# A change to a kernel

A Trainium2 kernel in raw Bass. Each change is traced through the code before it is run; then its result is given, and at the end why.

## The inputs

From the reference program:

~~~python
D_MODEL = 1024
BATCH = 1
SEQ = 1024
DEPTH = 1
N_BRANCHES = 4
BRANCH_WIDTH = D_MODEL // 4
RMS_EPS = 1e-6
CONV_WIDTH = 4
GLA_HEADS = 4
GLA_DV = BRANCH_WIDTH // GLA_HEADS
GLA_DK = GLA_DV // 2
GLA_RANK = 16
GLA_GATE_NORM = 16.0
GLA_CHUNK = 64
GLA_QK_W = GLA_HEADS * GLA_DK
GLA_V_W = GLA_HEADS * GLA_DV
LRU_WIDTH = BRANCH_WIDTH
LRU_BLOCKS = 4
LRU_C = 8.0
DIFF_HEADS = 4
DIFF_DV = BRANCH_WIDTH // DIFF_HEADS
DIFF_DH = DIFF_DV // 2
DIFF_QK_W = DIFF_HEADS * 2 * DIFF_DH
DIFF_V_W = DIFF_HEADS * DIFF_DV
Q_BLOCK = 128
GDN_HEADS = 4
GDN_DK = BRANCH_WIDTH // GDN_HEADS
GDN_DV = BRANCH_WIDTH // GDN_HEADS
GDN_CHUNK = 64
GDN_QK_W = GDN_HEADS * GDN_DK
GDN_V_W = GDN_HEADS * GDN_DV
IN_SPLITS = (GLA_QK_W, GLA_QK_W, GLA_V_W, GLA_V_W, 2 * GLA_RANK,
             LRU_WIDTH, LRU_WIDTH,
             DIFF_QK_W, DIFF_QK_W, DIFF_V_W,
             2 * GDN_QK_W + GDN_V_W, GDN_V_W, 4 * GDN_HEADS)
D_IN = sum(IN_SPLITS)
MEM_LEN = 256
XATTN_HEADS = 4
TOP_K = 2
~~~

The reference program's inputs, by name, type and shape:

~~~text
x: float32 [1, 1024, 1024]
mem: float32 [1, 256, 1024]
mix_norm: float32 [1, 1024]
w_in: float32 [1, 1024, 3120]
gla_lr_up: float32 [1, 2, 16, 128]
gla_lr_bias: float32 [1, 2, 128]
gla_norm: float32 [1, 64]
lru_conv_w: float32 [1, 4, 256]
lru_conv_b: float32 [1, 256]
lru_w_a: float32 [1, 2, 4, 64, 64]
lru_b_a: float32 [1, 2, 256]
lru_w_x: float32 [1, 2, 4, 64, 64]
lru_b_x: float32 [1, 2, 256]
lru_lambda: float32 [1, 2, 256]
diff_lq1: float32 [1, 32]
diff_lk1: float32 [1, 32]
diff_lq2: float32 [1, 32]
diff_lk2: float32 [1, 32]
diff_norm: float32 [1, 64]
gdn_conv_w: float32 [1, 4, 768]
gdn_a_log: float32 [1, 2, 4]
gdn_dt_bias: float32 [1, 2, 4]
gdn_norm: float32 [1, 64]
merge_w: float32 [1, 4, 1024, 1024]
merge_b: float32 [1, 4, 1024]
branch_up: float32 [1, 4, 256, 1024]
mix_out: float32 [1, 1024, 1024]
xattn_norm: float32 [1, 1024]
mem_norm: float32 [1, 1024]
xattn_wq: float32 [1, 1024, 1024]
xattn_wkv: float32 [1, 1024, 2048]
xattn_wo: float32 [1, 1024, 1024]
moe_norm: float32 [1, 1024]
moe_w_group: float32 [1, 1024, 4]
moe_b_group: float32 [1, 4]
moe_w_expert: float32 [1, 1024, 32]
moe_b_expert: float32 [1, 32]
moe_w1: float32 [1, 32, 1024, 512]
moe_w3: float32 [1, 32, 1024, 512]
moe_w2: float32 [1, 32, 512, 1024]
final_norm: float32 [1024]
~~~

## The kernel

This version passes the check below. Parts that the changes do not touch are left out, as marked.

~~~python
import math
from contextlib import ExitStack
import concourse.bass as bass
from concourse import mybir
P = 128
T = 1024
D = 1024
KT = D // P
TT = T // P
NH = 4
WS = 256.0
GSCALE = 1 / 16
NLAND = 4
EARLY = (2, 3, 4, 5)
LATE = (0, 3)
PSCALE = 16.0
NE = 32
NG = 4
GE = NE // NG
DE = D // 2
KE = DE // P
NOV = (2 * T - 1) // P
NBLK = NE + NOV
BATCHES = ((0, 3), (3, 6), (6, 8))
# ... lines 25 to 27 left out
U32 = mybir.dt.uint32
ALU = mybir.AluOpType
ACT = mybir.ActivationFunctionType
AX = mybir.AxisListType
EPS = 1e-6
LN_EXP = "natural_log_exp_and_others"
SILU = "silu_and_others"
GQ, GK, GV, GOG, GLR = 0, 128, 256, 512, 768
LX, LG = 800, 1056
DQ, DK, DV = 1312, 1568, 1824
NQKV, NZ, NBA = 2080, 2848, 3104
C_MERGEB = 0
C_LRB = 32
C_LCW = 34
C_LCB = 42
C_LBA = 44
C_LBX = 48
C_LAM = 52
C_GCW = 56
C_MGAIN = 80
NCOLS = 88
R_GLAN, R_DIFFN, R_GDNN = 0, 64, 128
R_ALOG, R_DTB = 192, 200
R_DL = 208
R_BG, R_BE = 336, 340
NROWS = 372
class Counter:
    def __init__(self, sem, name, known):
        self.sem, self.name, self.n, self.known, self.found = sem, name, 0, known, {}
    def mark(self, *key):
        self.n += 1
        assert key not in self.found, (self.name, key)
        self.found[key] = self.n
        return self.sem, 1
    def at(self, *key):
        if self.known is None:
            return self.sem, 1
        return self.sem, self.known[self.name][key]
    def last(self):
        return self.sem, self.n
def plan_panels(A):
    panels = []
    def kview(w):
        return w.rearrange("(k p) n -> p k n", p=P)
    def add(name, parts, groups):
        nk = max(k0 + s.shape[1] for s, k0, c0 in parts)
        panels.append(dict(name=name, parts=parts, nk=nk, groups=groups))
    w_in = kview(A["w_in"])
    def fm(name, c, n=2):
        return [(name, jt, half) for jt in range(n) for half in range(2)]
    def tm(name):
        return [(name, tp) for tp in range(TT // 2)]
    def proj(name, col, groups):
        add(name, [(w_in[:, :, col:col + 256], 0, 0)], groups)
    def merge(i):
        mw = kview(A["merge_w"][i])
        up = kview(A["branch_up"][i])
        for q in range(4) if i != 3 else LATE:
            pairs = [[(kind, i, 2 * q + jt, half) for half in range(2)] for jt in range(2) for kind in ("gate", "up")]
            if (i, q) != (3, 0):
                pairs = [[pairs[2 * jt][half], pairs[2 * jt + 1][half]] for jt in range(2) for half in range(2)]
            add(f"merge{i}{q}", [(mw[:, :, q * 256:q * 256 + 256], 0, 0), (up[:, :, q * 256:q * 256 + 256], KT, 0)],
                [kind for pair in pairs for kind in pair])
            if (i, q) == (3, 0):
                add("late3", [(up[:, :, 128 * j:128 * j + 256], j - EARLY[0], 0) for j in EARLY[::2]],
                    [("up", 3, j, half) for j in EARLY for half in range(2)])
    def early(*qs):
        for q in qs:
            add(f"early{q}", [(kview(A["merge_w"][3])[:, :, q * 256:q * 256 + 256], 0, 0)],
                [("gate", 3, 2 * q + jt, half) for jt in range(2) for half in range(2)])
# ... lines 98 to 130 left out
    at = [0]
    index = {p["name"]: i for i, p in enumerate(panels)}
    def parts_of(kind):
        return 1 if kind[0] == "up" else 4
# ... lines 135 to 169 left out
    for tt in range(TT // 2):
# ... lines 171 to 227 left out
    for tt in range(TT):
        late += [("norm_tile", "x1", tt)] + [None] * 3
    late += [None] * (64 + 32 + 18 - late.count(None))
    last = 2 * NH - 1
# ... lines 232 to 244 left out
def build(nc, A, out, known):
# ... lines 246 to 256 left out
    with ExitStack() as ctx:
        def sem(name):
            return ctx.enter_context(nc.semaphore(name))
        def counter(name):
            if name not in counters:
                counters[name] = Counter(sem(name), name, known)
            return counters[name]
        SB = ctx.enter_context(nc.sbuf_tensor("arena", [P, 52992], F32))
        PS = ctx.enter_context(nc.psum_tensor("psum", [P, 8, 512], F32))
        def f32(off, *shape):
            n = 1
            for s in shape:
                n *= s
            v = SB[:, off:off + n]
            if len(shape) == 2:
                v = v.rearrange("p (a b) -> p a b", b=shape[1])
            if len(shape) == 3:
                v = v.rearrange("p (a b c) -> p a b c", b=shape[1], c=shape[2])
            return v
        def f16(off, *shape):
            n = 1
            for s in shape:
                n *= s
            v = SB[:, off:off + n // 2].bitcast(F16)
            if len(shape) == 2:
                v = v.rearrange("p (a b) -> p a b", b=shape[1])
            if len(shape) == 3:
                v = v.rearrange("p (a b c) -> p a b c", b=shape[1], c=shape[2])
            return v
        at = [0]
        def take(n):
            at[0] += n
            return at[0] - n
# ... lines 290 to 296 left out
        H = (f16(take(4096), KT, T), f16(take(4096), KT, T))
        H_OFF = at[0] - 8192
        MG_OFF = take(8192)
        merged = f32(MG_OFF, KT, T)
        YP_OFF = take(4096)
        Y = [(f16(YP_OFF + 2048 * s, 2, T), f16(YP_OFF + 2048 * s + 1024, 2, T)) for s in range(2)]
        LAND = [f32(take(512), 2, 256) for _ in range(NLAND)]
        W = [(f16(take(1280), 10, 256), f16(take(1280), 10, 256)) for _ in range(2)]
        SG_OFF = take(2048)
        SG = [f32(SG_OFF + 512 * s, 512) for s in range(4)]
        gain_row = f32(SG_OFF, D)
        BR = take(0)
        BR_N = 52992 - BR
        X = f32(BR + 8192, TT, D)
        MP = (f16(BR, KT, T), f16(BR + 4096, KT, T))
        XH = [f32(BR + 16384 + 1024 * s, D) for s in range(2)]
        SQ = f32(BR + 18432, D)
        XSQ = f32(BR + 4104, D)
        sc0 = small
        def scol(n):
            nonlocal sc0
            sc0 += n
            assert sc0 <= 3840
            return f32(sc0 - n, n)
# ... lines 321 to 328 left out
        MEMT = (f16(MG_OFF, KT, 256), f16(MG_OFF + 1024, KT, 256))
        MEM = f32(YP_OFF, 2, D)
        XK = (f16(MG_OFF + 4096, KT, 256), f16(MG_OFF + 5120, KT, 256))
        XV = (f16(MG_OFF + 6144, 2, D), f16(MG_OFF + 7168, 2, D))
        H2 = H
        XQ = MP
        XO = XQ
        XP = [f32(YP_OFF + 1024 * s, 4, 256) for s in range(2)]
        XPT = [(f16(YP_OFF + 2048 + 1024 * s, 2, 512), f16(YP_OFF + 2560 + 1024 * s, 2, 512)) for s in range(2)]
        o = BR
        LXP = SB[:, o:o + 2056].rearrange("p (a b) -> p a b", b=1028)
        LU = f32(o + 2056, 2, T)
        LG_ = f32(o + 4104, 2, T)
        LHS = f32(o + 6152, 2, T)
        LR_, LI_, LA_, LTH, LM, LXI, LH1 = (f32(o + 8200 + 1024 * j, T) for j in range(7))
        LW = f32(MG_OFF, 8, P)
        GQK = f32(BR, 2, T)
        TA, TB, TC = (f32(BR + 2048 + 1024 * j, T) for j in range(3))
        GS = f32(BR + 2048, 64)
        GUP = f32(BR + 2048 + 64, 64)
        GST = [f32(BR + 5120 + 512 * s, 512) for s in range(2)]
        GBOTH = f32(BR + 8192, TT, 512)
        GO = f32(BR + 6144, TT, 256)
        GOGT = f32(BR + 8192, TT, 256)
        GTMP = f32(BR + 8192 + 2048, TT, 256)
        QT_ = f32(BR + 12288, T)
        KTM = f32(BR + 13312, TT, P)
        GSM = f32(BR + 14336, TT, 256)
        GLRT = f32(BR + 16384, T)
        GVT = f32(BR + 17408, TT, 256)
        LRUP = scol(256)
        g_em, g_ee, g_eem, g_mid, g_end = (scol(TT) for _ in range(5))
        DQT = (f16(BR, 2, T), f16(BR + 1024, 2, T))
        DKT = (f16(BR + 2048, 2, T), f16(BR + 3072, 2, T))
        DVT = (f16(BR + 4096, TT, 256), f16(BR + 5120, TT, 256))
        DO = f32(BR + 6144, TT, 256)
        DWH = f32(BR + 10112, 1920)
        DS = [f32(BR + 12032 + 2048 * s, 2, T) for s in range(2)]
        DAT = [(f16(BR + 16128 + 1024 * s, TT, P), f16(BR + 16640 + 1024 * s, TT, P)) for s in range(2)]
        QSTACK = (f16(BR + 8192, 2, T), f16(BR + 18176, 2, T))
        KSTACK = (f16(YP_OFF, 2, T), f16(YP_OFF + 1024, 2, T))
        DTMP = f32(BR + 16128, TT, 256)
# ... lines 371 to 375 left out
        NQ = f32(BR, 2, T)
        NK = f32(BR + 2048, 2, T)
        NKT = f32(BR + 4096, TT, 256)
        NVT = f32(BR + 6144, TT, 256)
        NO = f32(BR + 8192, TT, 256)
        NS = [f32(BR + 10240 + 256 * d, 2, P) for d in range(2)]
        OFF = ((slice(64, P), slice(0, 64)), (slice(0, 64), slice(64, P)))
        UN = BR + 11776
        LQ_OFF = (UN, YP_OFF + 2048)
        LQ = [f32(o, 2048) for o in LQ_OFF]
        NLT = [[f32(o + 1024 * d, NH, P) for d in range(2)] for o in LQ_OFF]
        NQT = [[f32(o + 1024 * d + 512, NH, P) for d in range(2)] for o in LQ_OFF]
        NX, NY, NZ_ = ([f32(UN + 2048 + 1536 * d + 512 * j, NH, P) for d in range(2)] for j in range(3))
        NKE, NKD, NWK, NQD, NVN = ([f32(UN + 5120 + 1280 * d + 256 * j, 2, P) for d in range(2)] for j in range(5))
        GDIAG = [f32(UN + 5120 + 1024 * b, 32, 32) for b in range(2)]
        XZC = [f32(BR + 10752 + 512 * s, 16, 32) for s in range(2)]
        INV_OFF = (BR + 8192, BR + 2048)
        NU = [f32(o, 32, 32) for o in INV_OFF]
        NUT = [f32(o + 1024, 32, 32) for o in INV_OFF]
        RAW = [SB[:, o:o + 2056].rearrange("p (a b) -> p a b", b=1028) for o in (UN, BR + 8184)]
        RAW_OF = {"nq": RAW[0], "nk": RAW[1], "nv": RAW[0]}
        NVF = f32(UN + 2056, 2, T)
        NSQ = f32(UN + 4104, 2, T)
        NZT = f32(UN, TT, 256)
        NTMP = f32(UN + 2048, TT, 256)
        assert UN + 7680 <= 52992, UN
        NBA_ = scol(128)
# ... lines 403 to 409 left out
        SLOT_OF = (0, 2, 1, 3)
        n_las, n_bes = n_t[2], n_t[3]
        LAS = n_las.rearrange("p (d c h) -> p d c h", d=2, c=TT)
        BES = n_bes.rearrange("p (d c h) -> p d c h", d=2, c=TT)
        BETA = n_beta.rearrange("p (d c h) -> p d c h", d=2, c=TT)
        LAd = n_la.rearrange("p (d c h) -> p d c h", d=2, c=TT)
        EG = n_eg.rearrange("p (k d c h) -> p k d c h", k=3, d=2, c=TT)
        CD = n_cd.rearrange("p (d c t) -> p d c t", d=2, c=TT)
        FIN = {
# ... lines 419 to 426 left out
        YSLOT = {1: 0, 0: 1, 2: 0, 3: 1}
        XLAND = [f32(H_OFF, KT, DE), f32(H_OFF + 4096, KT, DE), f32(H_OFF + 8192, KE, D)]
        XW = [tuple(f16(H_OFF + 12288 + 4096 * m + 2048 * s, *((KT, DE) if m < 2 else (KE, D))) for s in range(2)) for m in range(3)]
        XW_LAST = tuple(f16(H_OFF + 12288 + 2048 * s, KE, D) for s in range(2))
        XR = [f32(H_OFF + 24576 + 1024 * s, D) for s in range(2)]
        GU = f32(H_OFF + 26624, DE)
        GUT = tuple(f16(H_OFF + 27136 + 256 * s, KE, P) for s in range(2))
        assert H_OFF + 27648 <= SG_OFF
        o = SG_OFF + 1024
        WR = f32(o, KT, 36)
        K_INT = f32(o + 288, 88).bitcast(I32)
        K_F = f32(o + 376, 88)
        K_DESC, K_E, K_J, K_TOK = K_F[:, 0:32], K_F[:, 32:64], K_F[:, 64:80], K_F[:, 80:88]
        GATE = f32(o + 464, 2, TT)
        SLOT = f32(o + 480, 2, TT)
        SLOTU = f32(o + 496, 2 * TT).bitcast(U32)
        IDX = f32(o + 512, NBLK).bitcast(U32)
        OVI = f32(o + 561, 17).bitcast(I32)
        f_ss, f_r = f32(o + 580, TT), f32(o + 588, TT)
        K2_INT = f32(o + 600, NBLK + 1 + P).bitcast(I32)
        K2_F = f32(o + 776, NBLK + 1 + P)
        K_BLK, K_ROW = K2_F[:, 0:NBLK + 1], K2_F[:, NBLK + 1:NBLK + 1 + P]
        XT2 = [tuple(f16(BR + 16384 + 1024 * s + 512 * q, KT, P) for q in range(2)) for s in range(2)]
        XN = [f32(H_OFF + 16384 + 1024 * tt, D) for tt in range(TT)]
        WRP = tuple(scol(18 * KT).bitcast(F16).rearrange("p (k n) -> p k n", k=KT) for q in range(2))
        ST16, ONES16 = (scol(P // 2).bitcast(F16) for _ in range(2))
        XT = [tuple(f16(BR + 1024 * s + 512 * q, KT, P) for q in range(2)) for s in range(2)]
        YB = [f32(BR + 2048 + 1024 * s, 2, 512) for s in range(2)]
        SL = f32(BR + 4096, DE)
# ... lines 456 to 458 left out
        OH = f16(o + 1056, 2, TT, NE)
        r_pr = f32(o + 1312, 2 * TT, NE)
        t_tok = f16(o + 1824, 2, TT, NE)
        T_ROW = f16(o + 2080, 2 * TT, P)
        o += 3104
        r_lg, r_g4, r_w4, r_cnt, r_nov, r_inc, r_sb = (f32(o + 32 * j, NE) for j in range(7))
        r_gm, r_gs, r_m1, r_m2, r_x, r_ex, r_wm = (f32(o + 224 + 8 * j, TT) for j in range(7))
# ... lines 466 to 472 left out
        YG = [f32(H_OFF + 8192 * k, TT, D) for k in range(2)]
        XH_OUT = [YG[0][:, tt, :] for tt in range(TT)]
        WSRC = tuple(A[n].rearrange("e (p k) n -> p e k n", p=P) for n in ("w1", "w3", "w2"))
        XH_D, YROWS = A["xhat"], A["yrows"]
        def row_of(which, tt):
            return XH[tt % 2]
        def bc(ap, *shape):
            return ap.broadcast_to(list(shape))
        def heads(ap):
            return bc(ap.unsqueeze(2), P, NH, 64)
        def over(ap, n=NH):
            return bc(ap.unsqueeze(1), P, n, P)
# ... lines 485 to 487 left out
            def wt(c0, c1, k0=0):
                return [lambda k, q=q: w[q][:, k0 + k, c0:c1] for q in range(2)]
            def act(pair, c0, c1):
                return [lambda k, q=q: pair[q][:, k, c0:c1] for q in range(2)]
# ... lines 492 to 517 left out
        N_STACK = 16
# ... lines 519 to 523 left out
        def lo_of(c):
            return (pool_lo if c in pool_chunks else vec_lo).at(c)
        def emptied(g):
            kind = kind_of[g]
            if kind[0] in ("up", "mix", "wo", "wk", "wv", "wq", "dq", "dk", "dv"):
                return counter("vec_evac").at(g)
            return counter("act_evac").at(g)
        late = [n for n, k in enumerate(kind_of) if k[:2] == ("up", 3) and k[2] in EARLY]
        def bank_of(n):
            return PS[:, 2 + late.index(n) % 6 if n in late else n % 2, :]
        def bank_user(n):
            if n in late:
                return late[late.index(n) - 6] if late.index(n) >= 6 else -1
            return max([m for m in range(n) if m not in late and (n - m) % 2 == 0], default=-1)
# ... lines 538 to 543 left out
        def added(n):
            return counter("pool_merge" if kind_of[n][1] == 0 else "vec_merge").at(n)
        def gate_of(n):
            return g_of[("gate",) + kind_of[n][1:]]
        def up_of(n):
            return g_of[("up",) + kind_of[n][1:]]
        early = [n for n in gates if kind_of[n][1] == 3 and kind_of[n][2] in EARLY]
        def early_gate(kind):
            return f32(BR + 4096 * kind[3] + 512 * kind[2], 512)
# ... lines 553 to 555 left out
        N_PAR = 4
# ... lines 557 to 560 left out
        GAINS = ["x", "mem", "x1", "x2"]
# ... lines 562 to 568 left out
        LAST_MM = len(kind_of) - 1
        w_in = [[sem(f"w{n}_in{half}") for half in range(2)] for n in (1, 3, 2)]
        w_hi = [sem(f"w{n}_hi") for n in (1, 3, 2)]
        w_lo = [sem(f"w{n}_lo") for n in (1, 3, 2)]
        rows_in = [sem(f"rows_in{s}") for s in range(2)]
        y_out = [sem(f"y_out{s}") for s in range(2)]
        pe_xt, pe_a1, pe_a3, pe_gt, pe_y = (sem(f"expert_pe_{n}") for n in ("xt", "a1", "a3", "gt", "y"))
        pe_used = (pe_a1, pe_a3, pe_y)
        act_sl, act_xt, act_gt, act_y = (sem(f"expert_act_{n}") for n in ("silu", "xt", "gt", "y"))
        vec_g, vec_xt, vec_gt = (sem(f"expert_vec_{n}") for n in ("g", "xt", "gt"))
        y_in = [sem(f"y_in{tt}") for tt in range(TT)]
        out_done = sem("out_done")
        spare_rows = sem("spare_rows")
        def after(eng, semaphore, value):
            if not (isinstance(value, int) and value <= 0):
                eng.wait_ge(semaphore, value)
        def experts(eng, prologue, period, epilogue):
            prologue()
            period(0, 0, 0)
            period(1, 1, 0)
            with eng.Fori(1, NE // 2 - 1) as n:
                period(2 * n, 0, n)
                period(2 * n + 1, 1, n)
            period(NE - 2, 0, NE // 2 - 1)
            period(NE - 1, 1, NE // 2 - 1)
            epilogue()
        def known_to_be(e, last):
            return isinstance(e, int) and e == last
        def pieces(e, m):
            return XW_LAST if m == 2 and known_to_be(e, NE - 1) else XW[m]
        def half_of(w, half):
            n = w.shape[1] // 2
            return w[:, half * n:half * n + n, :]
        def make_hi(e, m, half):
            act = nc.scalar
            act.wait_ge(w_in[m][half], 16 * e + 16)
            if m == 2 and known_to_be(e, NE - 1):
                act.wait_ge(pe_a1, NE)
            elif half == 0:
                after(act, pe_used[m], (1, 1, 2)[m] * e)
            nc.scalar.activation(half_of(pieces(e, m)[0], half), half_of(XLAND[m], half), ACT.Copy, scale=WS).then_inc(w_hi[m], 1)
        def make_lo(e, m, half):
            nc.vector.wait_ge(w_hi[m], 2 * e + half + 1)
            hi, lo = pieces(e, m)
            nc.vector.scalar_tensor_tensor(half_of(lo, half), half_of(XLAND[m], half), WS, half_of(hi, half),
                                           ALU.mult, ALU.subtract).then_inc(w_lo[m], 1)
        def beyond(eng, body):
            number = eng.value_load(OVI[0:1, 16:17], min_val=0, max_val=NOV)
            with eng.Fori(0, NOV) as j:
                with eng.If(number > j):
                    body(j + NE, j)
            return number
        @block.tensor
        def _(pe):
            for step in schedule:
# ... lines 624 to 755 left out
                elif what == "diff_qk":
# ... lines 757 to 763 left out
                    for m in range(2):
                        if u:
                            pe.wait_ge(*v.at("max", u - 1, m))
                        for half in range(2):
                            mm = nc.tensor.matmul(PS[:, 2 + 2 * m + half, :], QSTACK[h % 2][:, m, qt * P:qt * P + P],
# ... lines 769 to 1026 left out
            def table_beyond():
                pe.wait_ge(*v.at("table_beyond"))
                for j in range(2 * TT):
                    mm = nc.tensor.matmul(PS[:, 7, 300:300 + NOV], T_ROW[:, j, :], t_blk[:, j, :], start=j == 0, stop=j == 2 * TT - 1)
                mm.then_inc(*q.mark("table_beyond"))
                down(NE - 1)
            def x_tr(e, s, n):
                pe.wait_ge(rows_in[s], 16 * n + 16)
                after(pe, act_xt, 2 * e)
                after(pe, vec_xt, 2 * e)
                xs = XR[s].rearrange("p (q k) -> p k q", k=KT)
                for k in range(KT):
                    tr = nc.tensor.transpose(PS[:, k // 4, (k % 4) * P:(k % 4) * P + P], xs[:, k, :], ident)
                    if k % 4 == 3:
                        tr.then_inc(pe_xt, 1)
            def product(bank, left, right, m, e, columns, done):
                n = right[0].shape[1]
                for k in range(n):
                    if k % (n // 2) == 0:
                        pe.wait_ge(w_lo[m], 2 * e + 1 + 2 * k // n)
                    for a, b in ((0, 0), (0, 1), (1, 0)):
                        mm = nc.tensor.matmul(PS[:, bank, :], left[a][:, k, :], right[b][:, k, columns],
                                              start=k + a + b == 0, stop=(k == n - 1 and a == 1))
                mm.then_inc(done, 1)
            def up(e, s, n):
                pe.wait_ge(act_xt, 2 * e + 2)
                pe.wait_ge(vec_xt, 2 * e + 2)
                after(pe, vec_g, e)
                product(2, XT[s], XW[0], 0, e, slice(0, DE), pe_a1)
                product(3, XT[s], XW[1], 1, e, slice(0, DE), pe_a3)
            def g_tr(e):
                pe.wait_ge(vec_g, e + 1)
                after(pe, vec_gt, e)
                gs = GU.rearrange("p (q k) -> p k q", k=KE)
                for k in range(KE):
                    tr = nc.tensor.transpose(PS[:, 4, k * P:k * P + P], gs[:, k, :], ident)
                tr.then_inc(pe_gt, 1)
            def down(e):
                pe.wait_ge(vec_gt, e + 1)
                after(pe, act_y, 2 * e)
                for half in range(2):
                    product(5 + half, GUT, pieces(e, 2), 2, e, slice(half * 512, half * 512 + 512), pe_y)
            def period(e, s, n):
                up(e, s, n)
                if not known_to_be(e, NE - 1):
                    x_tr(e + 1, 1 - s, n + s)
                if not known_to_be(e, 0):
                    down(e - 1)
                g_tr(e)
            def block_beyond(e, j):
                x_tr(e, 0, j + NE // 2)
                up(e, 0, j + NE // 2)
                g_tr(e)
                down(e)
# ... lines 1081 to 1084 left out
        def _(sp):
# ... lines 1086 to 1150 left out
            def load(e, m, done):
                for half in range(2):
                    sp.wait_ge(w_lo[m], 2 * done - 1 + half)
                    sp.dma_start(half_of(XLAND[m], half).unsqueeze(1), WSRC[m][:, bass.ds(e, 1), half * (KT, KT, KE)[m] // 2:(half + 1) * (KT, KT, KE)[m] // 2])\
                        .then_inc(w_in[m][half], 16)
            def ahead(e, s, n):
                for m in range(2):
                    if not (isinstance(e, int) and e >= NE - 2):
                        load(e + 2, m, e + 2)
                if not (known_to_be(e, 0) or known_to_be(e, NE - 1)):
                    load(e + 1, 2, e + 1)
            def load_beyond(e, j):
                expert = sp.value_load(OVI[0:1, bass.ds(j, 1)], min_val=0, max_val=NE - 1)
                for m in range(3):
                    load(expert, m, e)
            experts(sp, lambda: [load(1, m, 1) for m in range(3)], ahead, lambda: None)
            sp.wait_ge(*counter("vec_route").at("gates"))
            beyond(sp, load_beyond)
            for tt in range(TT):
                sp.wait_ge(*counter("vec_final").at("out", tt))
                sp.dma_start(out[tt * P:tt * P + P, :], XH_OUT[tt]).then_inc(out_done, 16)
            sp.wait_ge(out_done, 16 * TT)
        landed, n_land = {}, [0] * NLAND
        for i, p in enumerate(panels):
            for k in range(0, p["nk"], 2):
                c = chunk0[i] + k // 2
                n_land[c % NLAND] += 16 * sum(k0 <= k < k0 + s.shape[1] for s, k0, c0 in p["parts"])
                landed[c] = n_land[c % NLAND]
        @block.scalar
        def _(act):
            S = nc.scalar
            for step in schedule:
# ... lines 1183 to 1192 left out
                elif what == "evac":
# ... lines 1194 to 1201 left out
                    if name == "gate":
                        slot = gate_no[n] % 2
                        if gate_no[n] >= 2 and gates[gate_no[n] - 2] in early:
                            act.wait_ge(gate_out[slot], 16 * sum(m < n and gate_no[m] % 2 == slot for m in early))
                        elif gate_no[n] >= 2:
                            act.wait_ge(*counter("vec_evac").at(up_of(gates[gate_no[n] - 2])))
# ... lines 1208 to 1462 left out
                elif what == "diff_exp":
# ... lines 1464 to 1467 left out
                    for m in range(2):
                        act.wait_ge(*v.at("max", u, m))
                        S.activation(DS[u % 2][:, m, :], DS[u % 2][:, m, :], ACT.Exp, scale=-1.0,
                                     bias=d_mx[u % 2][:, m:m + 1], accum_out=d_l[u % 2][:, m:m + 1])\
# ... lines 1472 to 1660 left out
            act.wait_ge(*v.at("top_diff"))
            S.activation(r_ex, r_x, ACT.Exp).then_inc(*a.mark("top_exp"))
            S.preload_act_table_set(SILU)
            for m in (1, 2):
# ... lines 1665 to 1668 left out
            def silu(e):
                act.wait_ge(pe_a1, e + 1)
                after(act, vec_g, e)
                S.activation(SL, PS[:, 2, :], ACT.Silu, scale=1 / WS).then_inc(act_sl, 1)
            def x_copy(e, s):
                for half in range(2):
                    act.wait_ge(pe_xt, 2 * e + 1 + half)
                    S.activation(XT[s][0][:, 4 * half:4 * half + 4, :], PS[:, half, :].rearrange("p (k n) -> p k n", k=4),
                                 ACT.Copy).then_inc(act_xt, 1)
            def y_copy(e, s, n):
                after(act, y_out[s], 16 * n)
                for half in range(2):
                    act.wait_ge(pe_y, 2 * e + 1 + half)
                    S.activation(YB[s][:, half, :], PS[:, 5 + half, :], ACT.Copy, scale=1 / (WS * GSCALE)).then_inc(act_y, 1)
                act.wait_ge(act_y, 2 * e + 2)
                S.dma_start(YROWS[bass.ds(e * P, P), :], YB[s].rearrange("p a b -> p (a b)")).then_inc(y_out[s], 16)
            def g_copy(e):
                act.wait_ge(pe_gt, e + 1)
                S.activation(GUT[0], PS[:, 4, :].rearrange("p (k n) -> p k n", k=KE), ACT.Copy).then_inc(act_gt, 1)
# ... lines 1688 to 1706 left out
            def block_beyond(e, j):
                for m in range(3):
                    make_hi(e, m, 0)
                    make_hi(e, m, 1)
                x_copy(e, 0)
                silu(e)
                g_copy(e)
                y_copy(e, 0, j + NE // 2)
# ... lines 1715 to 1719 left out
            for t0, t1 in BATCHES:
                for tt in range(t0, t1):
                    act.wait_ge(*v.at("sum", tt))
                    S.activation(YG[1][:, tt, :], X[:, tt, :], ACT.Square, accum_out=f_ss[:, tt:tt + 1]).then_inc(*a.mark("sq", tt))
                act.wait_ge(*a.last())
                S.activation(f_r[:, t0:t1], f_ss[:, t0:t1], ACT.Ln, scale=1 / D, bias=eps_col).then_inc(*a.mark("ln", t0))
# ... lines 1726 to 1728 left out
        def _(dve):
            V = nc.vector
            def log1p(x, z, q, s, c, key, half=1.0):
                dve.wait_ge(*c.last())
                V.tensor_scalar(z, x, 2.0, None, ALU.add).then_inc(*c.mark(key, "d"))
                dve.wait_ge(*c.last())
                V.reciprocal(z, z).then_inc(*c.mark(key, "r"))
                dve.wait_ge(*c.last())
                V.tensor_tensor(z, z, x, ALU.mult).then_inc(*c.mark(key, "z"))
# ... lines 1738 to 1749 left out
            for step in schedule:
# ... lines 1751 to 1891 left out
                elif what == "lru_pre":
# ... lines 1893 to 1896 left out
                    dve.wait_ge(*v.last())
                    V.tensor_tensor(l_t, lam, l_q, ALU.min).then_inc(*v.mark("nabs"))
                    dve.wait_ge(*counter("act_lru").at("e"))
                    log1p(l_e, l_z, l_q, l_s, v, "log1p")
                    V.tensor_scalar(l_q, lam, -1.0, 0.0, ALU.mult, ALU.max).then_inc(*v.mark("relu"))
                    dve.wait_ge(*v.last())
                    V.tensor_tensor(l_s, l_s, l_q, ALU.add).then_inc(*v.mark("sp"))
# ... lines 1904 to 1949 left out
                elif what == "gla_scan":
# ... lines 1951 to 1953 left out
                    dve.wait_ge(*v.at("z", d))
                    V.scalar_tensor_tensor(TA, TA, 0.0, TB, ALU.max, ALU.add).then_inc(*v.mark("sp", d))
                    dve.wait_ge(*v.last())
                    for c in range(TT):
# ... lines 1958 to 1979 left out
                elif what == "gla_s":
# ... lines 1981 to 2002 left out
                    V.scalar_tensor_tensor(st.rearrange("p (h n) -> p h n", h=NH), PS[:, 2:6, 0:P], 3e38,
                                           over(inc_b if d else inc_f), ALU.min, ALU.mult).then_inc(*v.mark("st", d, i))
                elif what == "gla_o":
                    d, i = step[1:]
# ... lines 2007 to 2056 left out
                elif what == "diff_qk":
# ... lines 2058 to 2060 left out
                    if qt == 0:
                        dve.wait_ge(*a.at("w"))
                        if u:
                            dve.wait_ge(*v.at("max", u - 1, 1))
                        slope = 2.0 ** (-8.0 / NH)
                        V.tensor_scalar(DWH, DWH, slope if h else -slope * 32 ** 0.5, None, ALU.mult).then_inc(*v.mark("wh", h))
                        dve.wait_ge(*v.last())
                    for m in range(2):
# ... lines 2069 to 2072 left out
                        V.tensor_tensor_reduce(out=DS[u % 2][:, m, :], in0=PS[:, 2 + 2 * m:4 + 2 * m, :].rearrange("p a b -> p (a b)"),
                                               in1=DWH[:, 896 - P * qt:896 - P * qt + T], scale=-32 ** -0.5, scalar=3e38,
                                               op0=ALU.add, op1=ALU.min, accum_out=d_mx[u % 2][:, m:m + 1])\
                            .then_inc(*v.mark("max", u, m))
                elif what == "diff_comb":
                    u = step[1]
                    v, a, q = counter("vec_diff"), counter("act_diff"), counter("pe_diff")
                    dve.wait_ge(*a.at("p", u, 1))
                    if u >= 2:
                        dve.wait_ge(*a.at("o", u - 2))
                    V.reciprocal(d_rl[u % 2], d_l[u % 2]).then_inc(*v.mark("rl", u))
                    dve.wait_ge(*v.last())
                    V.scalar_tensor_tensor(d_c[u % 2], d_l[u % 2][:, 0:1], d_rl[u % 2][:, 1:2], d_lam[:, 3:4], ALU.mult, ALU.mult)\
# ... lines 2086 to 2121 left out
                elif what == "gdn_scal":
# ... lines 2123 to 2132 left out
                    dve.wait_ge(*v.last())
                    V.tensor_tensor(n_t[1], n_t[0], n_t[2], ALU.min).then_inc(*v.mark("nabs"))
                    dve.wait_ge(*a.at("e"))
                    log1p(n_t[1], n_t[2], n_t[3], n_la, v, "log1p")
                    V.scalar_tensor_tensor(n_t[0], n_t[0], 0.0, n_la, ALU.max, ALU.add).then_inc(*v.mark("sp"))
                    dve.wait_ge(*v.last())
                    dve.wait_ge(*a.at("al"))
# ... lines 2140 to 2142 left out
                elif what == "gdn_gam":
                    v, a = counter("vec_gdnp"), counter("act_gdnp")
                    dve.wait_ge(*a.at("eg"))
                    for by_slot, by_head in ((n_las, n_la), (n_bes, n_beta)):
                        for u in range(2):
                            V.tensor_copy(by_slot.rearrange("p (a u t) -> p a u t", u=2, t=2)[:, :, u, :],
                                          by_head.rearrange("p (a t u) -> p a t u", t=2, u=2)[:, :, :, u])\
                                .then_inc(*v.mark("slots", by_slot is n_bes, u))
                    for par in range(2):
                        hp = slice(64 * par, 64 * par + 64)
# ... lines 2153 to 2155 left out
                elif what == "gdn_a":
# ... lines 2157 to 2159 left out
                    for d in range(2):
                        c = i if d == 0 else TT - 1 - i
                        B1, B2 = (PS[:, 3 + 3 * d + b, :].rearrange("p (h n) -> p h n", h=NH) for b in range(2))
                        if part == 1:
# ... lines 2164 to 2169 left out
                            BB = PS[:, 3 + 3 * d:5 + 3 * d, :]
# ... lines 2171 to 2175 left out
                elif what == "gdn_inv":
                    b, first_row, next_row = step[1:]
                    v = counter("vec_gdn")
                    U, UT = NU[b], NUT[b]
# ... lines 2180 to 2247 left out
                elif what == "xattn_n":
                    g = step[1]
                    v, a, q = (counter(f"{e}_xattn") for e in ("vec", "act", "pe"))
                    for j in range(2):
                        dve.wait_ge(*a.at("p", g, 2 * j + 1))
                        V.reciprocal(x_l[g % 2][:, 2 * j:2 * j + 2], x_l[g % 2][:, 2 * j:2 * j + 2]).then_inc(*v.mark("rl", g, j))
                        dve.wait_ge(*v.last())
                        V.tensor_tensor(XP[g % 2][:, 2 * j:2 * j + 2, :], XP[g % 2][:, 2 * j:2 * j + 2, :],
# ... lines 2256 to 2275 left out
            NEG = 1e30
            def then(instruction, *key):
                instruction.then_inc(*v.mark(*key))
                dve.wait_ge(*v.last())
            def first(dst, diff, w, n, key):
                then(V.scalar_tensor_tensor(w, diff, 0.0, bc(K_DESC[:, 32 - n:32].unsqueeze(1), P, TT, n), ALU.is_ge, ALU.mult), *key, "weighted")
                then(V.tensor_reduce(r_wm, w, AX.X, ALU.max), *key, "first")
                then(V.tensor_tensor(dst, w, bc(r_wm.unsqueeze(2), P, TT, n), ALU.is_equal), *key, "one")
# ... lines 2284 to 2323 left out
            def slots_and_gates():
# ... lines 2325 to 2334 left out
                then(V.tensor_tensor(r_pos, pos, r_mk, ALU.add), "rank_shifted")
                then(V.scalar_tensor_tensor(r_pos, bc(K_E.unsqueeze(1), P, TT, NE), float(P), r_pos, ALU.mult, ALU.add), "slots")
                then(V.tensor_tensor(by_choice, chosen, bc(r_pos.rearrange("p t e -> p (t e)").unsqueeze(1), P, 2, TT * NE), ALU.mult), "slot_of")
                slots = SLOT.rearrange("p k t -> p (k t)")
                then(V.tensor_reduce(slots, r_pr, AX.X, ALU.add), "slot")
                then(V.tensor_tensor(t_ge, bc(slots.unsqueeze(2), P, 2 * TT, NOV + 1), bc(K_BLK[:, NE:].unsqueeze(1), P, 2 * TT, NOV + 1), ALU.is_ge),
                     "slot_ge")
                then(V.tensor_reduce(t_sum, t_ge[:, :, 0:NOV], AX.X, ALU.add), "slot_block")
                then(V.scalar_tensor_tensor(t_row, t_sum, -float(P), slots, ALU.mult, ALU.add), "slot_row")
                then(V.tensor_scalar(t_row, t_row, -float(P * (NE - 1)), None, ALU.add), "slot_row0")
                dve.wait_ge(*a.at("top_exp"))
                then(V.tensor_copy(SLOTU, slots), "slots_int")
                then(V.tensor_reduce(r_gs, e4, AX.X, ALU.add), "group_sum")
                then(V.tensor_scalar(r_gm, r_ex, 1.0, None, ALU.add), "pair_sum")
                then(V.tensor_tensor(r_gs, r_gs, r_gm, ALU.mult), "sums")
                then(V.reciprocal(GATE[:, 0, :], r_gs), "gate0")
                then(V.tensor_tensor(GATE[:, 1, :], GATE[:, 0, :], r_ex, ALU.mult), "gate1")
                then(V.tensor_tensor(r_cmp, bc(K_J.unsqueeze(2), P, 16, NE), bc(r_inc.unsqueeze(1), P, 16, NE), ALU.is_ge), "ends")
                then(V.tensor_reduce(r_ov[:, 0:16], r_cmp, AX.X, ALU.add), "owners")
                then(V.tensor_copy(r_ov[:, 16:17], r_inc[:, NE - 1:NE]), "number")
                then(V.tensor_copy(OVI, r_ov), "owners_int")
            def rows_beyond():
                then(V.tensor_tensor(T_ROW, bc(K_ROW.unsqueeze(1), P, 2 * TT, P), bc(t_row.unsqueeze(2), P, 2 * TT, P), ALU.is_equal),
                     "slot_row_one")
                then(V.tensor_tensor(t_blk, t_ge[:, :, 0:NOV], t_ge[:, :, 1:NOV + 1], ALU.subtract), "slot_block_one")
                for k in range(2):
                    blk = t_blk[:, k * TT:k * TT + TT, :]
                    then(V.tensor_tensor(blk, blk, bc(K_TOK.unsqueeze(2), P, TT, NOV), ALU.mult), "table_beyond" if k else "table_beyond0")
            def index_beyond():
                dve.wait_ge(*q.at("table_beyond"))
                then(V.tensor_copy(IDX[:, NE:NBLK], PS[:, 7, 300:300 + NOV]), "gates")
            def g_mul(e):
                dve.wait_ge(act_sl, e + 1)
                dve.wait_ge(pe_a3, e + 1)
                after(dve, pe_gt, e)
                V.scalar_tensor_tensor(GU, PS[:, 3, :], GSCALE / WS, SL, ALU.mult, ALU.mult).then_inc(vec_g, 1)
            def x_copy(e, s):
                for half in range(2):
                    dve.wait_ge(act_xt, 2 * e + 1 + half)
                    ks = slice(4 * half, 4 * half + 4)
                    V.tensor_tensor(XT[s][1][:, ks, :], PS[:, half, :].rearrange("p (k n) -> p k n", k=4), XT[s][0][:, ks, :],
                                    ALU.subtract).then_inc(vec_xt, 1)
            def g_copy(e):
                dve.wait_ge(act_gt, e + 1)
                V.tensor_tensor(GUT[1], PS[:, 4, :].rearrange("p (k n) -> p k n", k=KE), GUT[0], ALU.subtract).then_inc(vec_gt, 1)
# ... lines 2380 to 2398 left out
            def first_rows():
                x_copy(0, 0)
                slots_and_gates()
            def block_beyond(e, j):
                for m in range(3):
                    make_lo(e, m, 0)
                    make_lo(e, m, 1)
                x_copy(e, 0)
                g_mul(e)
                g_copy(e)
            experts(dve, first_rows, period, index_beyond)
            beyond(dve, block_beyond)
            v, a = counter("vec_final"), counter("act_final")
            def sums(t0, t1):
                for tt in range(t0, t1):
                    dve.wait_ge(y_in[tt], 32)
                    for k in range(2):
                        V.scalar_tensor_tensor(X[:, tt, :], YG[k][:, tt, :], GATE[:, k, tt:tt + 1], X[:, tt, :], ALU.mult, ALU.add)\
                            .then_inc(*v.mark(*(("sum", tt) if k else ("sum0", tt))))
                        if k == 0:
                            dve.wait_ge(*v.last())
            def results(t0, t1):
                dve.wait_ge(*a.at("r", t0))
                for tt in range(t0, t1):
                    V.scalar_tensor_tensor(XH_OUT[tt], X[:, tt, :], f_r[:, tt:tt + 1], gain_row, ALU.mult, ALU.mult)\
                        .then_inc(*v.mark("out", tt))
            dve.wait_ge(gain_in, 16 * (len(GAINS) + 1))
            sums(*BATCHES[0])
            for b in range(1, len(BATCHES)):
                sums(*BATCHES[b])
                results(*BATCHES[b - 1])
            results(*BATCHES[-1])
        @block.gpsimd
        def _(pool):
            G = nc.gpsimd
            c = counter("pool_const")
            def select(dst, src, pattern, base, ch, op, fill, key):
                G.affine_select(out=dst, in_=src, compare_op=op, fill=fill, base=base, pattern=pattern, channel_multiplier=ch)\
                    .then_inc(*c.mark(*key))
# ... lines 2438 to 2441 left out
            ZERO_ROW = f32(YP_OFF, D)
# ... lines 2443 to 2466 left out
            for d in range(2):
                for lv in (5,):
                    B = 2 ** lv
# ... lines 2470 to 2476 left out
            for step in schedule:
# ... lines 2478 to 2520 left out
                elif what == "mm" and kind_of[gid[step[1], step[2]]] == ("nq", 0, 0) and step[3] == 0:
                    po = counter("pool_gdnp")
                    pool.wait_ge(*counter("pe_diff").at("tr", NH * TT - 1, 1))
                    pool.wait_ge(*counter("vec_diff").at("max", NH * TT - 1, 1))
                    G.memset(RAW[0][:, :, 0:2], 0.0).then_inc(*po.mark("pad0"))
                    G.memset(RAW[0][:, :, 2 + T:4 + T], 0.0).then_inc(*po.mark("pad"))
# ... lines 2527 to 2552 left out
                    def spread(dst, of, d):
                        src = XZC[s][:, 8 * of + 4 * d:8 * of + 4 * d + 4, :]
                        return G.tensor_tensor(dst.rearrange("p h (b c) -> p h b c", b=4), bc(src.unsqueeze(2), P, NH, 4, 32),
                                               bc(blk_of.unsqueeze(1).unsqueeze(3), P, NH, 4, 32), ALU.mult)
# ... lines 2557 to 2590 left out
            pool.wait_ge(*v.at("index"))
            for e in range(NE):
                after(pool, pe_xt, 2 * (e - 1))
                G.indirect_dma_start(XR[e % 2], None, XH_D, bass.IndirectOffsetOnAxis(IDX[:, e:e + 1], 0)).then_inc(rows_in[e % 2], 16)
            pool.wait_ge(*v.at("gates"))
            number = pool.value_load(OVI[0:1, 16:17], min_val=0, max_val=NOV)
            pool.wait_ge(y_out[1], 16 * NE // 2)
            pool.wait_ge(y_out[0], 16 * NE // 2)
            with pool.If(number > 0):
                for j in range(NOV):
                    with pool.If(number > j):
                        G.indirect_dma_start(XR[0], None, XH_D, bass.IndirectOffsetOnAxis(IDX[:, NE + j:NE + j + 1], 0)).then_inc(rows_in[0], 16)
                        pool.wait_ge(y_out[0], 16 * NE // 2 + 16 * (j + 1))
            for tt in range(TT):
                for k in range(2):
                    G.indirect_dma_start(YG[k][:, tt, :], None, YROWS, bass.IndirectOffsetOnAxis(SLOTU[:, k * TT + tt:k * TT + tt + 1], 0))\
                        .then_inc(y_in[tt], 16)
    return {n: k.found for n, k in counters.items()}
def pack_small(inputs, np):
    cols = np.zeros((P, NCOLS), np.float32)
    cols[:, C_MGAIN:C_MGAIN + KT] = inputs["moe_norm"][0].reshape(KT, P).T
    cols[:, C_MERGEB:C_MERGEB + 32] = inputs["merge_b"][0].reshape(4 * KT, P).T
    cols[:, C_LRB:C_LRB + 2] = inputs["gla_lr_bias"][0].T
    cols[:, C_LCW:C_LCW + 8] = inputs["lru_conv_w"][0].reshape(4, 2, P).transpose(2, 1, 0).reshape(P, 8)
    cols[:, C_LCB:C_LCB + 2] = inputs["lru_conv_b"][0].reshape(2, P).T
    cols[:, C_LBA:C_LBA + 4] = inputs["lru_b_a"][0].reshape(4, P).T
    cols[:, C_LBX:C_LBX + 4] = inputs["lru_b_x"][0].reshape(4, P).T
    cols[:, C_LAM:C_LAM + 4] = inputs["lru_lambda"][0].reshape(4, P).T
    cols[:, C_GCW:C_GCW + 24] = inputs["gdn_conv_w"][0].reshape(4, 6, P).transpose(2, 1, 0).reshape(P, 24)
    rows = np.concatenate([
        inputs["gla_norm"][0], inputs["diff_norm"][0], inputs["gdn_norm"][0], inputs["gdn_a_log"][0].ravel(),
        inputs["gdn_dt_bias"][0].ravel(), inputs["diff_lq1"][0], inputs["diff_lk1"][0], inputs["diff_lq2"][0],
        inputs["diff_lk2"][0], inputs["moe_b_group"][0], inputs["moe_b_expert"][0]])
    lru_w = np.zeros((P, 8, P), np.float32)
    for d in range(2):
        for gate, name in enumerate(("lru_w_a", "lru_w_x")):
            for b in range(4):
                s = slice(64 * (b % 2), 64 * (b % 2) + 64)
                lru_w[s, 4 * d + 2 * gate + b // 2, s] = inputs[name][0, d, b]
    lr_up = np.zeros((32, 256), np.float32)
    for d in range(2):
        lr_up[16 * d:16 * d + 16, P * d:P * d + P] = inputs["gla_lr_up"][0, d]
    router_w = np.concatenate([inputs["moe_w_group"][0], inputs["moe_w_expert"][0]], axis=1)
    gains = np.stack([inputs["mix_norm"][0], inputs["mem_norm"][0], inputs["xattn_norm"][0], inputs["moe_norm"][0], inputs["final_norm"]])
    return {"cols": cols, "rows": rows, "lru_w": lru_w, "lr_up": lr_up, "gains": gains, "router_w": router_w}
def kernel(**inputs):
# ... lines 2637 to 2646 left out
    def program(known):
        nc = _bacc.Bacc("TRN2", target_bir_lowering=False, num_devices=1)
        A = {n[3:-5]: nc.dram_tensor(n, v.shape, mybir.dt.from_np(v.dtype), kind="ExternalInput").ap()
             for n, v in arrays.items()}
        out = nc.dram_tensor("out_0_dram", (1, T, D), F32, kind="ExternalOutput").ap()
        A["gdn_lq"] = nc.dram_tensor("gdn_lq", (TT, P, 2048), F32, kind="Internal").ap()
        A["early_gates"] = nc.dram_tensor("early_gates", (2 * len(EARLY), P, 512), F32, kind="Internal").ap()
        A["gdn_diag"] = nc.dram_tensor("gdn_diag", (2, 32, 4096), F32, kind="Internal").ap()
        A["gdn_inv"] = nc.dram_tensor("gdn_inv", (2, 2, 32, 4096), F32, kind="Internal").ap()
        A["xhat"] = nc.dram_tensor("xhat", (T, D), F32, kind="Internal").ap()
        A["yrows"] = nc.dram_tensor("yrows", (NBLK * P, D), F32, kind="Internal").ap()
        return nc, build(nc, A, out[0], known)
# ... lines 2659 to 2662 left out
~~~

## The check

Each version is built for the chip and then run in the instruction-level simulator with its race detector on. The run must end, and the outputs must be finite and agree with the reference within bounds. A version can fail by a data race, a semaphore race, a deadlock, NaN or inf, wrong values, a read of memory that it has not written, or a refusal by the build. The simulator fills memory that was never written with NaN and refuses most reads of bytes that still belong to an earlier tile.

## Change 1, to the kernel above

~~~diff
--- before.py
+++ after.py
@@ -443,6 +443,7 @@
         IDX = f32(o + 512, NBLK).bitcast(U32)
         OVI = f32(o + 561, 17).bitcast(I32)
         f_ss, f_r = f32(o + 580, TT), f32(o + 588, TT)
+        SLOT_SORTED, swapped = f32(o + 580, 2, TT), f32(o + 580, TT)
         K2_INT = f32(o + 600, NBLK + 1 + P).bitcast(I32)
         K2_F = f32(o + 776, NBLK + 1 + P)
         K_BLK, K_ROW = K2_F[:, 0:NBLK + 1], K2_F[:, NBLK + 1:NBLK + 1 + P]
@@ -579,6 +580,7 @@
         y_in = [sem(f"y_in{tt}") for tt in range(TT)]
         out_done = sem("out_done")
         spare_rows = sem("spare_rows")
+        low_again = sem("low_rows_again")
         def after(eng, semaphore, value):
             if not (isinstance(value, int) and value <= 0):
                 eng.wait_ge(semaphore, value)
@@ -1165,6 +1167,8 @@
                     load(expert, m, e)
             experts(sp, lambda: [load(1, m, 1) for m in range(3)], ahead, lambda: None)
             sp.wait_ge(*counter("vec_route").at("gates"))
+            for tt in range(TT):
+                sp.wait_ge(y_in[tt], 16)
             beyond(sp, load_beyond)
             for tt in range(TT):
                 sp.wait_ge(*counter("vec_final").at("out", tt))
@@ -2343,12 +2347,22 @@
                 then(V.scalar_tensor_tensor(t_row, t_sum, -float(P), slots, ALU.mult, ALU.add), "slot_row")
                 then(V.tensor_scalar(t_row, t_row, -float(P * (NE - 1)), None, ALU.add), "slot_row0")
                 dve.wait_ge(*a.at("top_exp"))
-                then(V.tensor_copy(SLOTU, slots), "slots_int")
+                then(V.tensor_tensor(SLOT_SORTED[:, 0, :], SLOT[:, 0, :], SLOT[:, 1, :], ALU.min), "slot_low")
+                then(V.tensor_tensor(SLOT_SORTED[:, 1, :], SLOT[:, 0, :], SLOT[:, 1, :], ALU.max), "slot_high")
+                then(V.tensor_copy(SLOTU, SLOT_SORTED.rearrange("p k t -> p (k t)")), "slots_int")
+                then(V.tensor_tensor(swapped, SLOT[:, 0, :], SLOT[:, 1, :], ALU.is_gt), "swapped")
                 then(V.tensor_reduce(r_gs, e4, AX.X, ALU.add), "group_sum")
                 then(V.tensor_scalar(r_gm, r_ex, 1.0, None, ALU.add), "pair_sum")
                 then(V.tensor_tensor(r_gs, r_gs, r_gm, ALU.mult), "sums")
-                then(V.reciprocal(GATE[:, 0, :], r_gs), "gate0")
-                then(V.tensor_tensor(GATE[:, 1, :], GATE[:, 0, :], r_ex, ALU.mult), "gate1")
+                then(V.reciprocal(r_gs, r_gs), "gate0")
+                then(V.tensor_tensor(r_gm, r_gs, r_ex, ALU.mult), "gate1")
+                then(V.tensor_tensor(GATE[:, 0, :], r_gm, swapped, ALU.mult), "low_of_1")
+                then(V.tensor_tensor(GATE[:, 1, :], r_gs, swapped, ALU.mult), "high_of_0")
+                then(V.tensor_scalar(swapped, swapped, -1.0, 1.0, ALU.mult, ALU.add), "not_swapped")
+                then(V.tensor_tensor(r_gs, r_gs, swapped, ALU.mult), "low_of_0")
+                then(V.tensor_tensor(r_gm, r_gm, swapped, ALU.mult), "high_of_1")
+                then(V.tensor_tensor(GATE[:, 0, :], GATE[:, 0, :], r_gs, ALU.add), "gate_low")
+                then(V.tensor_tensor(GATE[:, 1, :], GATE[:, 1, :], r_gm, ALU.add), "gate_high")
                 then(V.tensor_tensor(r_cmp, bc(K_J.unsqueeze(2), P, 16, NE), bc(r_inc.unsqueeze(1), P, 16, NE), ALU.is_ge), "ends")
                 then(V.tensor_reduce(r_ov[:, 0:16], r_cmp, AX.X, ALU.add), "owners")
                 then(V.tensor_copy(r_ov[:, 16:17], r_inc[:, NE - 1:NE]), "number")
@@ -2412,17 +2426,19 @@
             def sums(t0, t1):
                 for tt in range(t0, t1):
                     dve.wait_ge(y_in[tt], 32)
-                    for k in range(2):
-                        V.scalar_tensor_tensor(X[:, tt, :], YG[k][:, tt, :], GATE[:, k, tt:tt + 1], X[:, tt, :], ALU.mult, ALU.add)\
-                            .then_inc(*v.mark(*(("sum", tt) if k else ("sum0", tt))))
-                        if k == 0:
-                            dve.wait_ge(*v.last())
+                    V.scalar_tensor_tensor(X[:, tt, :], YG[1][:, tt, :], GATE[:, 1, tt:tt + 1], YG[0][:, tt, :], ALU.mult, ALU.add)\
+                        .then_inc(*v.mark("sum", tt))
             def results(t0, t1):
                 dve.wait_ge(*a.at("r", t0))
                 for tt in range(t0, t1):
                     V.scalar_tensor_tensor(XH_OUT[tt], X[:, tt, :], f_r[:, tt:tt + 1], gain_row, ALU.mult, ALU.mult)\
                         .then_inc(*v.mark("out", tt))
             dve.wait_ge(gain_in, 16 * (len(GAINS) + 1))
+            for tt in range(TT):
+                dve.wait_ge(y_in[tt], 16)
+                V.scalar_tensor_tensor(YG[0][:, tt, :], YG[0][:, tt, :], GATE[:, 0, tt:tt + 1], X[:, tt, :], ALU.mult, ALU.add)\
+                    .then_inc(*v.mark("low", tt))
+            dve.wait_ge(*v.last())
             sums(*BATCHES[0])
             for b in range(1, len(BATCHES)):
                 sums(*BATCHES[b])
@@ -2594,17 +2610,33 @@
                 G.indirect_dma_start(XR[e % 2], None, XH_D, bass.IndirectOffsetOnAxis(IDX[:, e:e + 1], 0)).then_inc(rows_in[e % 2], 16)
             pool.wait_ge(*v.at("gates"))
             number = pool.value_load(OVI[0:1, 16:17], min_val=0, max_val=NOV)
+            pool.wait_ge(y_out[1], 16 * (NE // 2 - 1))
+            pool.wait_ge(y_out[0], 16 * NE // 2)
+            for m in range(2):
+                pool.wait_ge(w_lo[m], 2 * NE)
+                pool.wait_ge(w_hi[m], 2 * NE)
+            for tt in range(TT):
+                G.indirect_dma_start(YG[0][:, tt, :], None, YROWS, bass.IndirectOffsetOnAxis(SLOTU[:, tt:tt + 1], 0))\
+                    .then_inc(y_in[tt], 16)
             pool.wait_ge(y_out[1], 16 * NE // 2)
-            pool.wait_ge(y_out[0], 16 * NE // 2)
             with pool.If(number > 0):
                 for j in range(NOV):
                     with pool.If(number > j):
                         G.indirect_dma_start(XR[0], None, XH_D, bass.IndirectOffsetOnAxis(IDX[:, NE + j:NE + j + 1], 0)).then_inc(rows_in[0], 16)
                         pool.wait_ge(y_out[0], 16 * NE // 2 + 16 * (j + 1))
+                pool.wait_ge(*counter("vec_final").at("low", TT - 1))
+                for tt in range(TT):
+                    G.indirect_dma_start(YG[0][:, tt, :], None, YROWS, bass.IndirectOffsetOnAxis(SLOTU[:, tt:tt + 1], 0)).then_inc(low_again, 16)
+                pool.wait_ge(low_again, 16 * TT)
+                po = counter("pool_final")
+                for tt in range(TT):
+                    G.tensor_scalar(YG[0][:, tt, :], YG[0][:, tt, :], GATE[:, 0, tt:tt + 1], None, ALU.mult).then_inc(*po.mark("scaled", tt))
+                    pool.wait_ge(*po.last())
+                    G.tensor_tensor(YG[0][:, tt, :], YG[0][:, tt, :], X[:, tt, :], ALU.add).then_inc(*po.mark("low", tt))
+                pool.wait_ge(*po.last())
             for tt in range(TT):
-                for k in range(2):
-                    G.indirect_dma_start(YG[k][:, tt, :], None, YROWS, bass.IndirectOffsetOnAxis(SLOTU[:, k * TT + tt:k * TT + tt + 1], 0))\
-                        .then_inc(y_in[tt], 16)
+                G.indirect_dma_start(YG[1][:, tt, :], None, YROWS, bass.IndirectOffsetOnAxis(SLOTU[:, TT + tt:TT + tt + 1], 0))\
+                    .then_inc(y_in[tt], 16)
     return {n: k.found for n, k in counters.items()}
 def pack_small(inputs, np):
     cols = np.zeros((P, NCOLS), np.float32)
~~~

### Trace

1. The diff, in order.
- Names: `SLOT_SORTED` (16 columns at `o + 580`) and `swapped` (8 columns at `o + 580`).
- Semaphore `low_again`.
- SP: eight waits `y_in[tt] >= 16` before `beyond(sp, load_beyond)`.
- `slots_and_gates`: sorts the two slots, and makes `GATE[:, 0]` the gate of the lower slot and `GATE[:, 1]` that of the higher.
- DVE end: a "low" pass writes `YG[0] = YG[0] * GATE0 + X`, and `sums` does one operation after `y_in >= 32`.
- Pool: low gathers into `YG[0]` come earlier, with a repeat when `number > 0`. High gathers into `YG[1]` come last. Both the first low gather and the high gather raise `y_in[tt]` by 16.

2. Space and aliases of the new names. `SLOT_SORTED` covers 580 to 595, and `K2_INT` starts at 600. `OVI` ends at 577. It shares bytes with `f_ss` (580..587) and `f_r` (588..595). The printed uses of those are the final norm, whose `Square` waits for `v.at("sum", tt)`, later on DVE than all of `slots_and_gates`. No overlap in time is found in the printed lines.

3. Is the sort read correctly? "slot_low" writes columns 0..7 and "slot_high" columns 8..15. "slots_int" then copies all 16 to `SLOTU`, and only afterwards does "swapped" overwrite columns 0..7. `then` waits on `v.last()` after each instruction, so every same-engine read follows its write. `SLOT` itself stays intact for `is_gt`.

4. Gate arithmetic. Let g0 be the value in `r_gs` and g1 the value in `r_gm`. With s = 1 (slot 0 above slot 1): GATE0 = g1·1 + g0·0 and GATE1 = g0·1 + g1·0. With s = 0: GATE0 = 0 + g0 and GATE1 = 0 + g1. `-1*s + 1` gives the complement. The gates match the sorted slots.

5. Bytes under the early low gather. `YG[0]` is H_OFF..H_OFF+8191, which is exactly `XLAND[0]` and `XLAND[1]`. Their readers are `make_hi` and `make_lo` for m = 0, 1. Each expert adds 2 to `w_hi[m]` and 2 to `w_lo[m]`, so 64 is reached after expert 31. Pool waits `w_lo[m] >= 2 * NE` and `w_hi[m] >= 2 * NE`, both 64. The loads into them were consumed by those readers. Closed by these two waits.

6. Bytes under the high gather. `YG[1]` is H_OFF+8192..16383, over `XLAND[2]` and `XW[0]`. It still follows `y_out[1] >= 256`, meaning block 31's result has been stored. That comes after its down product, with `y_out[0] >= 256` also waited earlier. Unchanged in substance.

7. Rows of the early gather. `y_out[1] >= 16 * 15 = 240` covers blocks 1, 3, ..., 29; `y_out[0] >= 256` covers 0, 2, ..., 30. Block 31 may still be storing. With no overflow, the two experts of a token differ, so the lower slot is below 31·128 = 3968. The addressed rows are then all stored. Whether the detector judges an indirect read by its rows or by the whole `YROWS` is not shown. With rows, the bytes are disjoint for `number == 0`. With overflow, a lower slot may lie in block 31 or beyond, so the early read can meet the store or unwritten rows, although the branch gathers again. That is possible, and depends on the data.

8. Can the 240 wait be met by another mixture? `y_copy(31)` has `after(act, y_out[s], 16 * n)` with n = 15, so its store is issued only after 240 is reached. One store at a time is in flight per semaphore. The wait is sound.

9. Now `y_in[tt]`, `number == 0`, tt = 0. Pool issues the low gather `.then_inc(y_in[tt], 16)`, issues low gathers 1..7, waits `y_out[1] >= 256`, skips the `If`, and issues the high gather with `.then_inc(y_in[tt], 16)`. Does anything make Pool wait until the low gather has landed? `y_out[1]` is raised by ACT's result store, which has no dependency on the low gather. `low_again` and `vec_final "low"` are waited only inside `If(number > 0)`. So low and high gathers for one tt can both be in flight on one semaphore.

10. Who waits at an intermediate value? DVE has `dve.wait_ge(y_in[tt], 16)` before reading `YG[0][:, tt, :]`, and SP has `sp.wait_ge(y_in[tt], 16)`. The low DMA gives sixteen +1 increments and the high DMA gives sixteen more. A value of 16 may be, for example, 10 from low and 6 from high, with low's last six engines still writing. The Trainium skill's DMA page says exactly this: two DMAs in flight sharing one semaphore let a wait for the first pass early, and same-queue issue does not order completion. Before the change the only wait was for 32, the total, and was safe. tt = 3 and tt = 7 have the same pattern; for tt = 7 the distance between the issues is seven high gathers plus the `y_out[1]` wait, and none of it is a completion wait.

11. Does the consumer order close it? The high gather would be ordered if Pool waited on "low" from DVE outside the `If`. It does not. In the overflow branch Pool does wait for `vec_final "low"` at tt = 7, and the SP waits come before the `load_beyond` that leads there, so only the `number == 0` path is open. The missing order holds however quickly the low rows land; timing only decides whether stale bytes are read.

12. Overflow branch for hangs. SP waits for the low gathers, which depend only on experts 0..31. It then loads overflow weights over `YG[0]`. DVE runs `beyond` before "low", so that "low" output is junk. Pool waits for it, gathers again, waits `low_again >= 128`, scales, adds X, waits `po.last()`, then issues the high gathers. DVE's `sums` needs 32. No cycle appears.

13. Operand rules and DVE tail. The Pool operations use only SBUF, so the PSUM ban does not bite. "low" is waited with `v.last()` before `sums`; "sum" writes X, and the ACT square into `YG[1][:, tt, :]` waits for that same sum. `results` overwrites `YG[0]` after `a.at("r", t0)`, which follows the sums. These close.

14. Weighing. The `y_in` increments of the low and high gathers are unordered against the 16-waits whenever the overflow branch is skipped, on every schedule of that path. The `YROWS` overlap is conditional on the data or on how coarsely an indirect read is judged, and would be a data race. Stale `YG[0]` is a consequence of the first fault. The forecast is that the race detector reports a semaphore race on `y_in`.

Verdict before the run: it fails with a semaphore race (chance of passing: 17 in 100).

### Result

The version failed with a semaphore race.

~~~text
SemaphoreRace: Pool (I-18887) increments semaphore 174:y_in0 from 16 to 32 and is not ordered after SP (I-11940)'s wait for it >= 16, which can be met by Pool (I-18687) (incremented it to 16) and also by this update: on hardware the wait may pass after either.
~~~

## Trying a fix

Steps 9 and 10 found this: I-18687 is the low gather taking `y_in0` to 16, I-18887 the high gather taking it to 32, and I-11940 SP's wait. Each high gather needs Pool's own `y_in[tt] >= 16` first, which cures every `tt` and DVE's waits without another semaphore.

~~~diff
--- before.py
+++ after.py
@@ -2636,4 +2636,5 @@
                 pool.wait_ge(*po.last())
             for tt in range(TT):
+                pool.wait_ge(y_in[tt], 16)
                 G.indirect_dma_start(YG[1][:, tt, :], None, YROWS, bass.IndirectOffsetOnAxis(SLOTU[:, TT + tt:TT + tt + 1], 0))\
                     .then_inc(y_in[tt], 16)
~~~

Only the low gather can bring `y_in[tt]` to 16 now, so the second sixteen increments are ordered after the increments that SP and DVE count. The new wait depends on an already issued DMA, so it adds no cycle, and the total stays 32. What remains is the early read of `YROWS` beside block 31's store: by rows it is disjoint without overflow, but a detector that judges the whole tensor would report a data race. Chance of passing: 80 in 100.

The patched version passed the check.

The pass confirms that Pool's wait for 16 orders each high gather after its low gather has landed, for SP's waits and DVE's alike. The patch cures the fault. It gives up the overlap of the two gathers of one tile, which separate semaphores would keep. The pass does not show that the path with `number > 0` was taken, and the patched version was not run on a chip.

## Why change 1 failed

The deciding rule is a settled point of the race detector: an increment that a wait did not count is safe when it is ordered after the wait, or after the increments that the wait counted. The passing kernel also put both gathers on one semaphore, but its printed wait was for 32, the total, which counts both.

A chip can be harmed as well: increments of two DMAs in flight mix, so DVE could read `YG[0]` too early. That harm is not run.

The trace in hindsight. The forecast before the run was right. Steps 9 to 11 decided it, and they hold. The counts hold too: 240 is 16·15, 64 is 2·32, 3968 is 31·128. The patched version keeps the early gather's full `YROWS` operand and passes, so on the checked inputs that read beside block 31's store raised no report. This does not settle the overflow case of step 7. Step 2 spoke only for the printed uses of `f_ss` and `f_r`.

To carry over. When two DMAs raise one semaphore and a consumer waits for the count of the first alone, check that the second is issued only after that wait has passed or after the first DMA's full count has arrived; otherwise the consumer has to wait for the total of both, or each DMA gets its own semaphore.
